# A change to a kernel

A Trainium2 kernel in raw Bass. Each change is traced through the code before it is run; then its result is given, and at the end why.

## The inputs

From the reference program:

~~~python
D_MODEL = 1024
BATCH = 1
SEQ = 256
DEPTH = 1
DEC_BATCH = 8
DEC_SEQ = 8
PAST_LEN = 2048
PAGE_SIZE = 128
HEAD_DIM = 64
N_Q_HEADS = 8
N_KV_HEADS = 2
GROUP = N_Q_HEADS // N_KV_HEADS
ATTN_WIDTH = N_Q_HEADS * HEAD_DIM
KV_WIDTH = N_KV_HEADS * HEAD_DIM
WINDOW = 128
ROPE_THETA = 500000.0
ROPE_DIM = HEAD_DIM // 4
CONV_WIDTH = D_MODEL - ATTN_WIDTH
CONV_K = 31
MIX_WIDTH = ATTN_WIDTH + CONV_WIDTH
IN_WIDTH = ATTN_WIDTH + 2 * KV_WIDTH + 2 * CONV_WIDTH
N_EXPERTS = 32
TOP_K = 4
D_FF = D_MODEL
SWIGLU_LIMIT = 7.0
SWIGLU_ALPHA = 1.702
MOE_BLOCK = 256
RMS_EPS = 1e-5
LN_EPS = 1e-5
kernel_name = "hymba_swa_sink_conformer_conv_moe_step"
_drawn_inputs = setup_inputs
def setup_inputs(seed: int = 0) -> dict:
    key = jax.random.key(seed)
    ks = jax.random.split(key, 24)
    f32 = jnp.float32
    nrm = lambda k, shape, s: jax.random.normal(k, shape, f32) * s
    return {
        "x_prompt": nrm(ks[0], (BATCH, SEQ, D_MODEL), 1.0),
        "x_sample": nrm(ks[1], (DEC_BATCH, DEC_SEQ, D_MODEL), 1.0),
        "cache_k": nrm(ks[2], (DEPTH, DEC_BATCH, WINDOW, N_KV_HEADS, HEAD_DIM), 1.0),
        "cache_v": nrm(ks[3], (DEPTH, DEC_BATCH, WINDOW, N_KV_HEADS, HEAD_DIM), 1.0),
        "state_conv": nrm(ks[4], (DEPTH, DEC_BATCH, CONV_K - 1, CONV_WIDTH), 0.5),
        "attn_norm_g": 1.0 + nrm(ks[5], (DEPTH, D_MODEL), 0.01),
        "w_in": nrm(ks[6], (DEPTH, D_MODEL, IN_WIDTH), D_MODEL ** -0.5),
        "attn_sinks": nrm(ks[7], (DEPTH, N_Q_HEADS), 0.5),
        "conv_w": nrm(ks[8], (DEPTH, CONV_K, CONV_WIDTH), CONV_K ** -0.5),
        "conv_b": nrm(ks[9], (DEPTH, CONV_WIDTH), 0.01),
        "conv_ln_g": 1.0 + nrm(ks[10], (DEPTH, CONV_WIDTH), 0.01),
        "conv_ln_b": nrm(ks[11], (DEPTH, CONV_WIDTH), 0.01),
        "w_out": nrm(ks[12], (DEPTH, MIX_WIDTH, D_MODEL), MIX_WIDTH ** -0.5),
        "ffn_norm_g": 1.0 + nrm(ks[13], (DEPTH, D_MODEL), 0.01),
        "router_w": nrm(ks[14], (DEPTH, D_MODEL, N_EXPERTS), D_MODEL ** -0.5),
        "router_b": nrm(ks[15], (DEPTH, N_EXPERTS), 0.01),
        "w1": nrm(ks[16], (DEPTH, N_EXPERTS, D_MODEL, 2 * D_FF), D_MODEL ** -0.5),
        "b1": nrm(ks[17], (DEPTH, N_EXPERTS, 2 * D_FF), 0.01),
        "w2": nrm(ks[18], (DEPTH, N_EXPERTS, D_FF, D_MODEL), D_FF ** -0.5),
        "b2": nrm(ks[19], (DEPTH, N_EXPERTS, D_MODEL), 0.01),
        "final_norm_g": 1.0 + nrm(ks[20], (D_MODEL,), 0.01),
    }
def setup_inputs(seed=0):
    import zlib
    import numpy as np
    out = dict(_drawn_inputs(seed))
    spreads = {}
    factors = {'attn_sinks': 8.0, 'b1': 8.0, 'b2': 8.0, 'final_norm_g': 5.882}
    for name, (base, spread) in spreads.items():
        noise = np.random.default_rng([zlib.crc32(name.encode()), seed]).standard_normal(out[name].shape)
        drawn = base * np.exp(spread * noise) if base else spread * noise
        out[name] = __import__('jax').numpy.asarray(drawn.astype(out[name].dtype))
    for name, factor in factors.items():
        out[name] = (out[name] * factor).astype(out[name].dtype)
    return out
~~~

## The kernel

This version passes the check below. Parts that the changes do not touch are left out, as marked.

~~~python
from contextlib import ExitStack
import concourse.bass as bass
from concourse import mybir
F32 = mybir.dt.float32
U32 = mybir.dt.uint32
I32 = mybir.dt.int32
ALU = mybir.AluOpType
ACT = mybir.ActivationFunctionType
AX = mybir.AxisListType
P = 128
D = 1024
KD = D // P
NT = 3
TOK = 320
TPAD = NT * P
PROMPT = 256
NB = 8
NS = 8
W = 128
HD = 64
G = 4
CW = 512
CJ = CW // P
TAPS = 31
CTX = TAPS - 1
E = 32
F = 1024
FT = F // P
SLOTS = 64
TOPK = 4
XB = 4
MAXB = 53
TRASH = 2 * TOK
EPS = 1e-5
LIMIT = 7.0
ALPHA = 1.702
C_ID, C_UP, C_ONE, C_ROT, C_IS = 0, 128, 256, 384, 512
C_IM = 640
C_IE = C_IM + MAXB
C_TK = C_IE + E
C_PAD = C_TK + NT
C_S1 = C_PAD + NT
C_S2 = C_S1 + 1
C_SG = C_S2 + 1
C_N = C_SG + G
A_COS, A_SIN = 0, TOK
A_CK = 2 * TOK
A_SK = A_CK + NT * 8
A_MP = A_SK + NT * 8
A_MS = A_MP + 2 * W
A_N = A_MS + 2 * 192
OUTS = 3 + 2 * (1 + NB) + 1 + NB
GROUPS = [(0, 4, 128, 0, 0), (1, 4, 128, 512, 1), (0, 4, 256, 1024, 2), (1, 4, 256, 2048, 4),
          (0, 2, 192, 3072, 6), (1, 2, 192, 3584, 7)]
def tables():
# ... lines 56 to 76 left out
    pos = np.concatenate([np.arange(PROMPT), np.tile(2048 + np.arange(NS), NB)]).astype(np.float32)
# ... lines 78 to 100 left out
def hybrid_step(nc, x_prompt, x_sample, cache_k, cache_v, state_conv, attn_norm_g, w_in, attn_sinks,
# ... lines 102 to 104 left out
    with ExitStack() as ctx:
        def sb(name, shape, dt=F32):
            return ctx.enter_context(nc.sbuf_tensor(name, shape, dt))
        def sem(name):
            return ctx.enter_context(nc.semaphore(name))
        def bc(ap, n):
            return ap.unsqueeze(len(ap.shape)).to_broadcast([*ap.shape, n])
        WA = sb("WA", [P, 16384])
        WB = sb("WB", [P, 16384])
# ... lines 114 to 138 left out
        SALL = c3
        C = sb("C", [P, C_N])
        ident = C[:, C_ID:C_ID + P]
        ones = C[:, C_ONE:C_ONE + P]
        X = sb("X", [P, NT, D])
        XT = sb("XT", [P, KD, TPAD])
        mixT = XT
        M1 = sb("M1", [P, 2752])
        A = M1[:, 0:A_N]
        kv = M1[:, 1344:2112].rearrange("p (i n) -> p i n", i=NT)
        sg = M1[:, 2112:2752].rearrange("p (j t) -> p j t", j=2)
        H = [M1[:, 0:1024], M1[:, 1024:2048]]
# ... lines 151 to 153 left out
        par = sb("par", [P, 28])
# ... lines 155 to 159 left out
        GT = M1[0:E, 2112:2112 + TPAD]
# ... lines 161 to 164 left out
        mx, nm, sd, rs, den = (small[:, 16 + 24 * n:40 + 24 * n].rearrange("p (g r) -> p g r", g=6) for n in range(5))
        cnt_i = sb("cnt_i", [1, 2 * E + 1], I32)
        gtab = sb("gtab", [SLOTS, MAXB], U32)
        stab = sb("stab", [P, MAXB], U32)
        wtab = sb("wtab", [P, MAXB])
        gcol = sb("gcol", [SLOTS, 1], U32)
        scol = sb("scol", [P, 1], U32)
        XTf = XT[:, :, :].rearrange("p k t -> p (k t)")
        Xf = X[:, :, :].rearrange("p i n -> p (i n)")
        lg = XTf[:, 0:96].rearrange("p (i e) -> p i e", i=NT)
        v8 = XTf[:, 96:120].rearrange("p (i k) -> p i k", i=NT)
# ... lines 176 to 178 left out
        gs = XTf[:, 144:147]
        mk = XTf[:, 148:160].rearrange("p (k i) -> p k i", k=TOPK)
        sk = XTf[:, 160:172].rearrange("p (k i) -> p k i", k=TOPK)
        oh = XTf[:, 192:576].rearrange("p (k i e) -> p k i e", k=TOPK, i=NT)
        tmp4 = XTf[:, 576:960].rearrange("p (k i e) -> p k i e", k=TOPK, i=NT)
        Mm = XTf[:, 960:1056].rearrange("p (i e) -> p i e", i=NT)
        Gg = XTf[:, 1056:1152].rearrange("p (i e) -> p i e", i=NT)
        rk = XTf[:, 1152:1248].rearrange("p (i e) -> p i e", i=NT)
        fl = XTf[:, 1248:1344].rearrange("p (i e) -> p i e", i=NT)
        bk = XTf[:, 1344:1440].rearrange("p (i e) -> p i e", i=NT)
        nb, inc, first, zero, cn = (XTf[:, 1440 + 32 * n:1472 + 32 * n] for n in range(5))
        ohm = XTf[:, 1600:1600 + 12 * MAXB].rearrange("p (k i m) -> p k i m", k=TOPK, i=NT)
        rhs = Xf[:, 0:24 * MAXB].rearrange("p (k i v m) -> p k i v m", k=TOPK, i=NT, v=2)
        ohs = Xf[:, 1280:2816].rearrange("p (k i s) -> p k i s", k=TOPK, i=NT)
        t1, inv, t2 = (XTf[:, 2300 + MAXB * n:2300 + MAXB * (n + 1)] for n in range(3))
        xg = Xf[0:SLOTS, 0:1024]
        xTe = Xf[:, 1024:1536]
        gate, lin = Xf[:, 1536:2048], Xf[:, 2048:2560]
        sig = Xf[:, 2560:3072]
        ysb = XTf[:, 0:512]
        swi = XTf[:, 512:1024]
        act_h = XTf[:, 1024:1536]
        hT = XTf[:, 1536:2048].rearrange("p (s h t) -> p s h t", s=4, h=2)
        sel = XTf[:, 2048:2304].rearrange("p (q s) -> p q s", q=4)
        fin = WA[:, 0:3072].rearrange("p (i n) -> p i n", i=NT)
        junk = WA[:, 3072:4096]
        gfin = WA[:, 4096:5120]
        b2_sb = WA[0:E, 5120:6144]
        PS = ctx.enter_context(nc.psum_tensor("PS", [P, 8, 512], F32))
        KVP = PS[:, 0:2, :].rearrange("p b n -> p (b n)")[:, 0:768].rearrange("p (i n) -> p i n", i=NT)
        consts_in, aconsts_in, x_in, rows_in = sem("consts_in"), sem("aconsts_in"), sem("x_in"), sem("rows_in")
        caches_in, late_in = sem("caches_in"), sem("late_in")
        ug_in = [sem("ug_in0"), sem("ug_in1")]
        kv_in, q_in, wout_in = sem("kv_in"), sem("q_in"), sem("wout_in")
        w1_in = [[sem(f"w1_in{u}{c}") for c in range(4)] for u in range(2)]
        w2_in = [sem("w2_in0"), sem("w2_in1")]
        tail_in = sem("tail_in")
        out_done, acc_init, y_out = sem("out_done"), sem("acc_init"), sem("y_out")
        h_out = [sem(f"h_out{i}") for i in range(NT)]
        names = ("pads early_tp par_ok st_ok pad_ok ssq_ok var_ok std_ok xn_ok xt_tp xt_v xt_a ug_done sg_ok a_ok "
                 "conv_ok kv_done kv_ok q_done q_ok rot_done rq_ok qT_ok krot_ok kT_tp kT_ok kc_tp kc_ok s_done s_evac nm_ok "
                 "exp_ok p_ok pt_done pt_ok o_done o_ok ln1 xc_ok sq_ok ln2 lnv_ok lns_ok z_ok mixc_ok "
                 "ct_tp ct_ok op_done x2_ok ssq2_ok var2_ok std2_ok h_ok h_tp hT_ok hT_used lg_done lgs_ok d_ok ge_ok m_ok g_ok rk_done an_ok "
                 "route_ok tab_done tab_ok gt_tp gt_ok vec act pool").split()
        S = {n: sem(n) for n in names}
        xg_ready, pool_step, xtp_ready, xT_ready = sem("xg_ready"), sem("pool_step"), sem("xtp_ready"), sem("xT_ready")
        gate_done, lin_done, g_ready, sig_ready = sem("gate_done"), sem("lin_done"), sem("g_ready"), sem("sig_ready")
        h_ready, htp_ready, hT_ready = sem("h_ready"), sem("htp_ready"), sem("hT_ready")
        yp_ready, y_ready, y_free, added = sem("yp_ready"), sem("y_ready"), sem("y_free"), sem("added")
        b1_in, vstep, turn, all_added, b2_in = (sem(n) for n in ("b1_in", "vstep", "turn", "all_added", "b2_in"))
        turned = sem("turned")
        fssq, fvar, fstd, b2_done, y_ok = sem("fssq"), sem("fvar"), sem("fstd"), sem("b2_done"), sem("y_ok")
        w1_v = w1.rearrange("l e (k p) n -> p (l e) k n", p=P)
        w2_v = w2.rearrange("l e (k p) n -> p (l e) k n", p=P)
        win_v = w_in[0].rearrange("(k p) n -> p k n", p=P)
        acc_t = acc_dram.rearrange("(i p h) n -> p i (h n)", p=P, h=2)
        nk_sv = nk_s[0].rearrange("b w h d -> b w (h d)")
        nv_sv = nv_s[0].rearrange("b w h d -> b w (h d)")
        def load_w1(eng, u, e, chunks=range(4)):
            for c in chunks:
                k0, n0 = 4 * (c % 2), F * (c // 2)
                src = w1_v[:, e, k0:k0 + 4, n0:n0 + F] if isinstance(e, int) else \
                    w1_v[:, bass.ds(e, 1), k0:k0 + 4, n0:n0 + F].rearrange("p o k n -> p (o k) n")
                eng.dma_start(w1buf[u][:, c], src).then_inc(w1_in[u][c], 16)
        def load_w2(eng, e):
            for c in range(2):
                src = w2_v[:, e, 4 * c:4 * c + 4, :] if isinstance(e, int) else \
                    w2_v[:, bass.ds(e, 1), 4 * c:4 * c + 4, :].rearrange("p o k n -> p (o k) n")
                eng.dma_start(w2buf[:, 4 * c:4 * c + 4, :], src).then_inc(w2_in[c], 16)
        def Hs(i):
            return H[i % 2]
        PT_ORDER = [(0, 0), (1, 0), (2, 0), (2, 1), (3, 0), (3, 1), (4, 0), (5, 0)]
        PT_BANK = [0, 1, 2, 3, 4, 3, 6, 7]
        PT_N = len(PT_ORDER)
        def pt_moves(n):
            g, kb = PT_ORDER[n]
            o, b = GROUPS[g][3], PT_BANK[n]
            if g < 4:
                return [(SALL[:, o + 512 * kb:o + 512 * kb + 512], PS[:, b, :])]
            return [(SALL[:, o:o + 256], PS[:, b, 0:256]), (SALL[0:64, o + 256:o + 512], PS[0:64, b, 256:512])]
        OB = [(1, 3), (4, 5), (0, 2)]
        BB = [(0, 1), (2, 4), (5, 6)]
        block = ctx.enter_context(nc.Block())
        @block.sync
        def _(sp):
            sp.dma_start(X[:, 0:2, :], x_prompt[0].rearrange("(i p) n -> p i n", p=P)).then_inc(x_in, 16)
            sp.dma_start(X[0:64, 2, :], x_sample.rearrange("b t n -> (b t) n")).then_inc(x_in, 16)
            for n in range(2):
                for o in (768, 1280):
                    o += 256 * n
                    sp.dma_start(win[:, :, o:o + 256], win_v[:, :, o:o + 256]).then_inc(ug_in[n], 16)
            sp.dma_start(win[:, :, 512:768], win_v[:, :, 512:768]).then_inc(kv_in, 16)
            sp.dma_start(win[:, :, 0:512], win_v[:, :, 0:512]).then_inc(q_in, 16)
            load_w1(sp, 0, 0, range(2))
            sp.wait_ge(S["q_done"], 4)
            load_w1(sp, 1, 1, range(3))
            sp.wait_ge(S["conv_ok"], CJ)
            sp.wait_ge(S["ct_tp"], 2)
            for h in range(2):
                sp.dma_start(wout[64 * h:64 * h + 64, 0:G, :],
                             w_out[0, 256 * h:256 * h + 256, :].rearrange("(g d) n -> d g n", g=G)).then_inc(wout_in, 16)
            sp.dma_start(wout[:, G:KD, :], w_out[0, 512:1024, :].rearrange("(j p) n -> p j n", p=P)).then_inc(wout_in, 16)
            sp.wait_ge(S["o_done"], 6)
            sp.wait_ge(S["mixc_ok"], CJ)
            load_w1(sp, 0, 0, range(2, 4))
            load_w1(sp, 1, 1, range(3, 4))
            sp.wait_ge(S["op_done"], NT)
            load_w2(sp, 0)
            sp.wait_ge(S["tab_ok"], 6)
            with sp.Fori(0, E // 2 - 1) as i:
                for u in range(2):
                    end = sp.value_load(cnt_i[0:1, bass.ds(2 * i + (E + u + 1), 1)], min_val=1, max_val=MAXB - 1)
                    sp.wait_ge(lin_done, end)
                    load_w1(sp, u, 2 * i + u + 2)
                    sp.wait_ge(yp_ready, end)
                    load_w2(sp, 2 * i + u + 1)
            end = sp.value_load(cnt_i[0:1, 2 * E - 1:2 * E], min_val=1, max_val=MAXB - 1)
            sp.wait_ge(lin_done, end)
            sp.wait_ge(yp_ready, end)
            load_w2(sp, E - 1)
            sp.dma_start(gfin, final_norm_g.partition_broadcast(P)).then_inc(tail_in, 16)
            sp.dma_start(b2_sb, b2[0]).then_inc(b2_in, 16)
            sp.wait_ge(all_added, 1)
            sp.dma_start(fin, acc_t).then_inc(tail_in, 16)
            for i in range(NT):
                sp.wait_ge(y_ok, i + 1)
                if i < 2:
                    sp.dma_start(y_prompt[0, P * i:P * i + P, :], fin[:, i, :]).then_inc(y_out, 16)
                else:
                    sp.dma_start(y_sample.rearrange("b t n -> (b t) n"), fin[0:64, i, :]).then_inc(y_out, 16)
            sp.wait_ge(y_out, 16 * NT)
        @block.scalar
        def _(act):
            step = [0]
            def own(ins):
                step[0] += 1
                ins.then_inc(S["act"], 1)
                act.wait_ge(S["act"], step[0])
# ... lines 317 to 342 left out
            act.wait_ge(S["early_tp"], 1)
            act.copy(par[:, :], PS[:, 7, 0:28]).then_inc(S["par_ok"], 1)
            act.copy(cwT[:, :, :], PS[:, 7, 32:32 + CJ * TAPS].rearrange("p (j t) -> p j t", j=CJ)).then_inc(S["par_ok"], 1)
            for j in range(CJ):
# ... lines 347 to 350 left out
            for k in range(1, KD, 2):
                act.wait_ge(S["xt_tp"], k + 1)
                act.activation(XT[:, k, :], PS[:, k, 0:TPAD], ACT.Copy, scale=par[:, k:k + 1]).then_inc(S["xt_a"], 1)
            for j in range(CJ):
                act.wait_ge(S["ug_done"], j + 1)
# ... lines 356 to 384 left out
            for j in range(CJ):
                act.wait_ge(S["z_ok"], j + 1)
                act.activation(mixT[:, G + j, 0:TOK], yc[:, j, :], ACT.Silu, scale=par[:, 20 + j:21 + j],
                               bias=par[:, 24 + j:25 + j]).then_inc(S["mixc_ok"], 1)
            for n in range(PT_N):
                act.wait_ge(S["pt_done"], n + 2 if n in (2, 4) else n + 1)
# ... lines 391 to 394 left out
                act.wait_ge(S["x2_ok"], 2 * i + 2)
                act.activation(junk2, X[:, i, :], ACT.Square, accum_out=ssq[:, i:i + 1]).then_inc(S["ssq2_ok"], 1)
                act.wait_ge(S["var2_ok"], i + 1)
                act.activation(std[:, i:i + 1], var[:, i:i + 1], ACT.Sqrt).then_inc(S["std2_ok"], 1)
            act.wait_ge(S["d_ok"], 1)
            act.activation(ge, ge, ACT.Exp).then_inc(S["ge_ok"], 1)
            act.wait_ge(S["gt_tp"], 1)
            act.copy(GT[:, :], PS[0:E, 5, 0:TPAD]).then_inc(S["gt_ok"], 1)
            act.wait_ge(S["tab_ok"], 6)
            total = act.value_load(cnt_i[0:1, 2 * E:2 * E + 1], min_val=E, max_val=MAXB - 1)
            with act.Fori(0, total) as m:
                act.wait_ge(g_ready, m + 1)
                act.activation(sig, gate, ACT.Sigmoid, scale=ALPHA).then_inc(sig_ready, 1)
                for c in range(2):
                    act.wait_ge(htp_ready, 2 * m + c + 1)
                    act.copy(hT[:, 2 * c:2 * c + 2], PS[:, 4 + c, 0:256].rearrange("p (s h t) -> p s h t", s=2, h=2))\
                        .then_inc(hT_ready, 1)
                act.wait_ge(y_free, m + 1)
                act.wait_ge(yp_ready, m + 1)
                act.activation(ysb, PS[:, 3, :], ACT.Copy, scale=wtab[:, bass.ds(m, 1)]).then_inc(y_ready, 1)
            for i in range(NT):
                act.wait_ge(fssq, 2 * i + 2)
# ... lines 417 to 420 left out
        def _(pe):
            mm = nc.tensor.matmul
            tp = nc.tensor.transpose
            def router(i):
                pe.wait_ge(S["h_ok"], i + 1)
                if i == 1:
                    pe.wait_ge(S["x2_ok"], 2)
                pair = [6, 7]
                if i:
                    pe.wait_ge(S["hT_ok"], i)
                for k in range(KD):
                    last = nc.tensor.transpose(PS[:, pair[k // 4], P * (k % 4):P * (k % 4) + P], Hs(i)[:, P * k:P * k + P], ident)
                last.then_inc(S["h_tp"], 1)
                pe.wait_ge(S["hT_ok"], i + 1)
                if i == 0:
                    pe.wait_ge(late_in, 32)
                    pe.wait_ge(S["x2_ok"], 2)
                for k in range(KD):
                    last = nc.tensor.matmul(PS[:, 1, E * i:E * i + E], hTr[:, k, :], rw[:, k, :], start=(k == 0), stop=(k == KD - 1))
                last.then_inc(S["lg_done"], 1)
            pe.wait_ge(consts_in, 16)
            pe.wait_ge(rows_in, 16 * 7)
            tp(PS[:, 7, 0:28], par_rows, ident[0:28, 0:28])
            for j in range(CJ):
                tp(PS[:, 7, 32 + TAPS * j:32 + TAPS * (j + 1)], cw_rows[:, P * j:P * j + P], ident[0:TAPS, 0:TAPS])
            for j in range(CJ):
                for q in range(2):
                    o = 256 * (j % 2) + 120 * q
                    last = tp(PS[:, 5 + j // 2, o:o + 120], st_rows[:, q, P * j:P * j + P], ident[0:120, 0:120])
            last.then_inc(S["early_tp"], 1)
            pe.wait_ge(S["xn_ok"], NT)
            for k in range(KD):
                if k == 4:
                    pe.wait_ge(S["st_ok"], CJ)
                    pe.wait_ge(S["par_ok"], 2)
                for i in range(NT):
                    last = tp(PS[:, k, P * i:P * i + P], xn[:, i, P * k:P * k + P], ident)
                last.then_inc(S["xt_tp"], 1)
            pe.wait_ge(S["xt_v"], KD // 2)
            pe.wait_ge(S["xt_a"], KD // 2)
            for j in range(CJ):
                if j % 2 == 0:
                    pe.wait_ge(ug_in[j // 2], 32)
                for n, o in enumerate((768, 1280)):
                    for k in range(KD):
                        last = mm(PS[:, 2 * j + n, 0:TOK], win[:, k, o + P * j:o + P * j + P], XT[:, k, 0:TOK],
                                  start=(k == 0), stop=(k == KD - 1))
# ... lines 468 to 534 left out
            for j in range(CJ):
                pe.wait_ge(S["sq_ok"], j + 1)
                mm(PS[:, 5, 0:TOK], ones, sg[:, j % 2, :], start=(j == 0), stop=(j == CJ - 1)).then_inc(S["ln2"], 1)
            def turn_p(n):
                g, kb = PT_ORDER[n]
                _, R, K, o, _ = GROUPS[g]
# ... lines 541 to 552 left out
                last.then_inc(S["pt_done"], 1)
            def values(n, bank, first_kb, last_kb):
                g, kb = PT_ORDER[n]
                h, o = GROUPS[g][0], GROUPS[g][3]
                hp = slice(64 * h, 64 * h + 64)
                pe.wait_ge(S["pt_ok"], n + 1)
                return mm(PS[hp, bank, :], kv[:, kb, P + 64 * h:P + 64 * h + 64], SALL[:, o + 512 * kb:o + 512 * kb + 512],
                          start=first_kb, stop=last_kb)
# ... lines 561 to 592 left out
            for i in range(NT):
                for n in range(2):
                    for k in range(KD):
                        last = mm(PS[:, OB[i][n], :], mixT[:, k, P * i:P * i + P], wout[:, k, 512 * n:512 * n + 512],
                                  start=(k == 0), stop=(k == KD - 1))
                last.then_inc(S["op_done"], 1)
                if i >= 1:
# ... lines 600 to 610 left out
            for i in range(NT):
                last = tp(PS[0:E, 5, P * i:P * i + P], Gg[:, i, :], ident)
            last.then_inc(S["gt_tp"], 1)
            pe.wait_ge(S["route_ok"], 1)
            for n in range(TOPK * NT):
                k, i = n // NT, n % NT
                last = mm(PS[:, 1, 0:2 * MAXB], ohs[:, k, i, :], rhs[:, k, i, :, :].rearrange("p v m -> p (v m)"),
                          start=(n == 0), stop=(n == TOPK * NT - 1))
            last.then_inc(S["tab_done"], 1)
            pe.wait_ge(S["tab_ok"], 6)
            pe.wait_ge(b1_in, 16)
            with pe.Fori(0, E // 2) as i:
                for u in range(2):
                    nblk = pe.value_load(cnt_i[0:1, bass.ds(2 * i + u, 1)], min_val=1, max_val=XB + 1)
                    at = pe.value_load(cnt_i[0:1, bass.ds(E + 2 * i + u, 1)], min_val=0, max_val=MAXB - 2)
                    with pe.Fori(0, nblk) as b:
                        m = at + b
                        pe.wait_ge(xg_ready, 16 * m + 16)
                        pe.sem_inc(turned, 1)
                        for k in range(KD):
                            last = tp(PS[:, 0, SLOTS * k:SLOTS * k + SLOTS], xg[:, P * k:P * k + P], ident[0:SLOTS, 0:SLOTS])
                        last.then_inc(xtp_ready, 1)
                        pe.wait_ge(xT_ready, m + 1)
                        for s, done in ((0, gate_done), (1, lin_done)):
                            for n in range(2):
                                mm(PS[64 * n:64 * n + 64, 1 + s, :], sel[:, 2 * s + n, :], b1q[:, :], start=True, stop=False)
                            for k in range(KD):
                                c = 2 * s + k // 4
                                if k % 4 == 0:
                                    pe.wait_ge(w1_in[u][c], 16 * i + 16)
                                for n in range(2):
                                    last = mm(PS[64 * n:64 * n + 64, 1 + s, :], xTe[:, SLOTS * k:SLOTS * k + SLOTS],
                                              w1buf[u][:, c, k % 4, 512 * n:512 * n + 512], start=False, stop=(k == KD - 1))
                            last.then_inc(done, 1)
                        for c in range(2):
                            pe.wait_ge(h_ready, 2 * m + c + 1)
                            for s in range(2):
                                o = P * (2 * c + s)
                                last = tp(PS[:, 4 + c, P * s:P * s + P], act_h[:, o:o + P], ident)
                            last.then_inc(htp_ready, 1)
                        for c in range(2):
                            pe.wait_ge(w2_in[c], 16 * (2 * i + u) + 16)
                        for s in range(4):
                            if s % 2 == 0:
                                pe.wait_ge(hT_ready, 2 * m + s // 2 + 1)
                            for h in range(2):
                                for n in range(2):
                                    last = mm(PS[64 * n:64 * n + 64, 3, :], hT[:, s, h, :], w2buf[:, 4 * h + s, 512 * n:512 * n + 512],
                                              start=(s == 0 and h == 0), stop=(s == 3 and h == 1))
                        last.then_inc(yp_ready, 1)
            pe.wait_ge(S["gt_ok"], 1)
            pe.wait_ge(b2_in, 16)
# ... lines 663 to 667 left out
        def _(dve):
            v = nc.vector
            step = [0]
            def own(ins):
                step[0] += 1
                ins.then_inc(S["vec"], 1)
                dve.wait_ge(S["vec"], step[0])
# ... lines 675 to 684 left out
            for k in range(0, KD, 2):
                dve.wait_ge(S["xt_tp"], k + 1)
                v.tensor_scalar(XT[:, k, :], PS[:, k, 0:TPAD], par[:, k:k + 1], None, ALU.mult).then_inc(S["xt_v"], 1)
            dve.wait_ge(caches_in, 16 * 3)
            for n in range(4):
# ... lines 690 to 697 left out
            ys = yc[:, :, PROMPT:TOK].rearrange("p j (b t) -> p j b t", b=NB)
            def gated(j):
                dve.wait_ge(S["sg_ok"], j + 1)
                v.tensor_tensor(aP[:, j, CTX:CTX + PROMPT], PS[:, 2 * j, 0:PROMPT], sg[:, j % 2, 0:PROMPT], ALU.mult)
                v.tensor_tensor(aS[:, j, :, CTX:CTX + NS], PS[:, 2 * j, PROMPT:TOK].rearrange("p (b t) -> p b t", b=NB),
                                sg[:, j % 2, PROMPT:TOK].rearrange("p (b t) -> p b t", b=NB), ALU.mult).then_inc(S["a_ok"], 1)
# ... lines 704 to 759 left out
            for g, (h, R, K, o, bank) in enumerate(GROUPS):
# ... lines 761 to 763 left out
                own(v.reciprocal(den[:, g, 0:R], den[:, g, 0:R]))
                v.tensor_tensor(s, s, bc(den[:, g, 0:R], K), ALU.mult).then_inc(S["p_ok"], 1)
            for n, bank in enumerate((0, 2)):
                dve.wait_ge(S["o_done"], 2 * n + 2)
# ... lines 768 to 773 left out
            dve.wait_ge(out_done, 16 * OUTS)
            def finish_rows(i):
                for n in range(2):
                    v.tensor_tensor(X[:, i, 512 * n:512 * n + 512], PS[:, OB[i][n], :], X[:, i, 512 * n:512 * n + 512], ALU.add)\
                        .then_inc(S["x2_ok"], 1)
                dve.wait_ge(S["ssq2_ok"], i + 1)
                v.tensor_scalar(var[:, i:i + 1], ssq[:, i:i + 1], 1.0 / D, EPS, ALU.mult, ALU.add).then_inc(S["var2_ok"], 1)
                dve.wait_ge(S["std2_ok"], i + 1)
                own(v.reciprocal(rstd[:, i:i + 1], std[:, i:i + 1]))
                if i == 2:
                    dve.wait_ge(h_out[0], 16)
                    dve.wait_ge(S["h_tp"], 1)
                v.tensor_scalar(Hs(i), X[:, i, :], rstd[:, i:i + 1], None, ALU.mult).then_inc(S["h_ok"], 1)
            def turn_rows(i):
                dve.wait_ge(S["h_tp"], i + 1)
                if i:
                    dve.wait_ge(S["lg_done"], i)
                v.tensor_tensor(hTr[:, :, :], PS[:, 6:8, :].rearrange("p b (k t) -> p (b k) t", k=4), bc(par[:, 8:16], P), ALU.mult)\
                    .then_inc(S["hT_ok"], 1)
# ... lines 793 to 805 left out
            step[0] += 1
            v.tensor_tensor(ge, v8[:, :, 0:TOPK], v8[:, :, 0:1].to_broadcast([P, NT, TOPK]), ALU.subtract).then_inc(S["d_ok"], 1)
            dve.wait_ge(S["vec"], step[0])
            own(v.tensor_copy(idf, i8[:, :, 0:TOPK]))
# ... lines 810 to 833 left out
            for b in range(2, XB + 1):
                v.scalar_tensor_tensor(fl, rk, float(SLOTS * b), fl, ALU.is_ge, ALU.add).then_inc(S["vec"], 1)
                v.scalar_tensor_tensor(nb, cn, float(SLOTS * b), nb, ALU.is_gt, ALU.add).then_inc(S["vec"], 1)
                step[0] += 2
                dve.wait_ge(S["vec"], step[0])
            own(v.tensor_tensor_scan(inc, nb, zero, 0.0, ALU.add, ALU.add))
            own(v.tensor_tensor(first, inc, nb, ALU.subtract))
            v.tensor_copy(cnt_i[0:1, 0:E], nb[0:1, :]).then_inc(S["tab_ok"], 1)
            v.tensor_copy(cnt_i[0:1, E:2 * E], first[0:1, :]).then_inc(S["tab_ok"], 1)
            v.tensor_copy(cnt_i[0:1, 2 * E:2 * E + 1], inc[0:1, E - 1:E]).then_inc(S["tab_ok"], 1)
            v.tensor_tensor(bk, fl, first.unsqueeze(1).to_broadcast([P, NT, E]), ALU.add)
            own(v.scalar_tensor_tensor(rk, fl, -float(SLOTS), rk, ALU.mult, ALU.add))
# ... lines 846 to 848 left out
            own(v.tensor_reduce(mk, tmp4[:, :, :, :], AX.X, ALU.add))
            for k in range(TOPK):
                last = v.tensor_tensor(tmp4[:, k], oh[:, k], rk, ALU.mult)
            own(last)
            v.tensor_reduce(sk, tmp4[:, :, :, :], AX.X, ALU.add)
            own(v.tensor_tensor(mk, mk, C[:, C_PAD:C_PAD + NT].unsqueeze(1).to_broadcast([P, TOPK, NT]), ALU.add))
            dve.wait_ge(acc_init, 16 * NT)
            for k in range(TOPK):
                v.tensor_tensor(ohm[:, k], C[:, C_IM:C_IM + MAXB].unsqueeze(1).to_broadcast([P, NT, MAXB]), bc(mk[:, k, :], MAXB),
                                ALU.is_equal)
                last = v.tensor_tensor(ohs[:, k], C[:, C_IS:C_IS + P].unsqueeze(1).to_broadcast([P, NT, P]), bc(sk[:, k, :], P),
                                       ALU.is_equal)
            own(last)
            for k in range(TOPK):
                v.tensor_tensor(rhs[:, k, :, 0, :], ohm[:, k], bc(C[:, C_TK:C_TK + NT], MAXB), ALU.mult)
                last = v.tensor_tensor(rhs[:, k, :, 1, :], ohm[:, k], bc(ge[:, :, k], MAXB), ALU.mult)
            last.then_inc(S["route_ok"], 1)
            dve.wait_ge(S["tab_done"], 1)
            v.tensor_copy(wtab[:, :], PS[:, 1, MAXB:2 * MAXB]).then_inc(S["tab_ok"], 1)
            own(v.tensor_copy(t1, PS[:, 1, 0:MAXB]))
            v.tensor_scalar(inv, t1, 0.0, C[:, C_S1:C_S1 + 1], ALU.is_equal, ALU.mult)
            v.tensor_scalar(gtab[:, :], t1[0:SLOTS], -1.0, 0.0, ALU.add, ALU.max).then_inc(S["tab_ok"], 1)
            own(v.tensor_scalar(t2, t1, 2.0, C[:, C_S2:C_S2 + 1], ALU.mult, ALU.add))
            v.tensor_tensor(stab[:, :], t2, inv, ALU.add).then_inc(S["tab_ok"], 1)
            dve.wait_ge(S["tab_ok"], 6)
            with dve.Fori(0, E) as e:
                nblk = dve.value_load(cnt_i[0:1, bass.ds(e, 1)], min_val=1, max_val=XB + 1)
                at = dve.value_load(cnt_i[0:1, bass.ds(E + e, 1)], min_val=0, max_val=MAXB - 2)
                with dve.Fori(0, nblk) as b:
                    m = at + b
                    v.tensor_copy(sel, bc(C[:, bass.ds(4 * e + C_ID, 4)], SLOTS))
                    dve.wait_ge(xtp_ready, m + 1)
                    v.tensor_tensor(xTe.rearrange("p (k s) -> p k s", k=KD), PS[:, 0, :].rearrange("p (k s) -> p k s", k=KD),
                                    bc(par[:, 8:16], SLOTS), ALU.mult).then_inc(xT_ready, 1)
                    dve.wait_ge(gate_done, m + 1)
                    v.tensor_scalar(gate, PS[:, 1, :], LIMIT, None, ALU.min).then_inc(g_ready, 1)
                    dve.wait_ge(sig_ready, m + 1)
                    v.tensor_tensor(swi, gate, sig, ALU.mult).then_inc(vstep, 1)
                    dve.wait_ge(lin_done, m + 1)
                    for c in range(2):
                        o = slice(256 * c, 256 * c + 256)
                        v.tensor_scalar(lin[:, o], PS[:, 2, o], LIMIT, -LIMIT, ALU.min, ALU.max).then_inc(vstep, 1)
                    for c in range(2):
                        o = slice(256 * c, 256 * c + 256)
                        dve.wait_ge(vstep, 3 * m + c + 2)
                        v.scalar_tensor_tensor(act_h[:, o], lin[:, o], 1.0, swi[:, o], ALU.add, ALU.mult).then_inc(h_ready, 1)
            dve.wait_ge(tail_in, 32)
            for i in range(NT):
                dve.wait_ge(b2_done, i + 1)
                for n in range(2):
                    f = fin[:, i, 512 * n:512 * n + 512]
                    v.tensor_tensor(f, PS[:, BB[i][n], :], f, ALU.add).then_inc(fssq, 1)
                dve.wait_ge(fvar, 2 * i + 1)
                v.tensor_scalar(var[:, i:i + 1], ssq[:, i:i + 1], 1.0 / D, EPS, ALU.mult, ALU.add).then_inc(fvar, 1)
                dve.wait_ge(fstd, i + 1)
                own(v.reciprocal(rstd[:, i:i + 1], std[:, i:i + 1]))
                v.scalar_tensor_tensor(fin[:, i, :], fin[:, i, :], rstd[:, i:i + 1], gfin, ALU.mult, ALU.mult).then_inc(y_ok, 1)
        @block.gpsimd
        def _(pool):
# ... lines 908 to 944 left out
            pool.wait_ge(out_done, 16 * OUTS)
            pool.sem_inc(turn, 1)
            for i in range(NT):
                pool.wait_ge(S["x2_ok"], 2 * i + 2)
                pool.dma_start(acc_t[:, i, :], X[:, i, :]).then_inc(acc_init, 16)
                pool.wait_ge(S["h_ok"], i + 1)
                pool.dma_start(h_dram[P * i:P * i + P, :], Hs(i)).then_inc(h_out[i], 16)
            pool.wait_ge(S["tab_ok"], 6)
            for i in range(NT):
                pool.wait_ge(h_out[i], 16)
            pool.wait_ge(acc_init, 16 * NT)
            total = pool.value_load(cnt_i[0:1, 2 * E:2 * E + 1], min_val=E, max_val=MAXB - 1)
            hmax = pool.to_reg(TPAD - 1)
            amax = pool.to_reg(2 * TPAD - 1)
            def gather(m):
                g.indirect_dma_start(out=xg, out_offset=None, in_=h_dram[:, :],
                                     in_offset=bass.IndirectOffsetOnAxis(ap=gcol[:, 0:1], axis=0),
                                     bounds_check=hmax, oob_is_err=True).then_inc(xg_ready, 16)
            pool.sem_inc(y_free, 1)
            g.tensor_copy(gcol[:, :], gtab[:, 0:1]).then_inc(turn, 1)
            pool.wait_ge(turn, 2)
            gather(0)
            with pool.Fori(0, total) as m:
                pool.wait_ge(xg_ready, 16 * m + 16)
                pool.wait_ge(xtp_ready, m + 1)
                pool.sem_inc(turn, 1)
                g.tensor_copy(gcol[:, :], gtab[:, bass.ds(m + 1, 1)]).then_inc(turn, 1)
                g.tensor_copy(scol[:, :], stab[:, bass.ds(m, 1)]).then_inc(turn, 1)
                pool.wait_ge(turn, 3 * m + 5)
                pool.sem_inc(pool_step, 1)
                gather(m + 1)
                pool.wait_ge(y_ready, m + 1)
                pool.sem_inc(pool_step, 1)
                g.indirect_dma_start(out=acc_dram[:, :], out_offset=bass.IndirectOffsetOnAxis(ap=scol[:, 0:1], axis=0),
                                     in_=ysb, in_offset=None, bounds_check=amax, oob_is_err=True,
                                     compute_op=ALU.add).then_inc(added, 16)
                pool.wait_ge(added, 16 * m + 16)
                pool.sem_inc(y_free, 1)
            pool.wait_ge(xg_ready, 16 * total + 16)
            pool.sem_inc(all_added, 1)
_INS = ["x_prompt", "x_sample", "cache_k", "cache_v", "state_conv", "attn_norm_g", "w_in", "attn_sinks",
        "conv_w", "conv_b", "conv_ln_g", "conv_ln_b", "w_out", "ffn_norm_g", "router_w", "router_b",
        "w1", "b1", "w2", "b2", "final_norm_g"]
_OUTS = [(1, PROMPT, D), (NB, NS, D), (1, 1, W, 2, HD), (1, 1, W, 2, HD), (1, 1, CTX, CW),
         (1, NB, W, 2, HD), (1, NB, W, 2, HD), (1, NB, CTX, CW)]
def kernel(**inputs):
    import numpy as _np
    import concourse.bacc as _bacc
# ... lines 993 to 997 left out
    for name, a in [*((n, inputs[n]) for n in _INS), ("consts", consts), ("aconsts", aconsts)]:
        a = _np.ascontiguousarray(a)
        arrays[f"in_{name}_dram"] = a
        args.append(nc.dram_tensor(f"in_{name}_dram", a.shape, _mybir.dt.from_np(a.dtype), kind="ExternalInput").ap())
    for i, shape in enumerate(_OUTS):
        args.append(nc.dram_tensor(f"out_{i}_dram", shape, F32, kind="ExternalOutput").ap())
    args.append(nc.dram_tensor("h_rows", (TPAD, D), F32, kind="Internal").ap())
    args.append(nc.dram_tensor("acc_rows", (2 * TPAD, D // 2), F32, kind="Internal").ap())
# ... lines 1006 to 1009 left out
~~~

## The check

Each version is built for the chip and then run in the instruction-level simulator with its race detector on. The run must end, and the outputs must be finite and agree with the reference within bounds. A version can fail by a data race, a semaphore race, a deadlock, NaN or inf, wrong values, a read of memory that it has not written, or a refusal by the build. The simulator fills memory that was never written with NaN and refuses most reads of bytes that still belong to an earlier tile.

## Change 1, to the kernel above

~~~diff
--- before.py
+++ after.py
@@ -29,7 +29,7 @@
 SLOTS = 64
 TOPK = 4
 XB = 4
-MAXB = 53
+MAXB = 54
 TRASH = 2 * TOK
 EPS = 1e-5
 LIMIT = 7.0
@@ -189,7 +189,7 @@
         nb, inc, first, zero, cn = (XTf[:, 1440 + 32 * n:1472 + 32 * n] for n in range(5))
         ohm = XTf[:, 1600:1600 + 12 * MAXB].rearrange("p (k i m) -> p k i m", k=TOPK, i=NT)
         rhs = Xf[:, 0:24 * MAXB].rearrange("p (k i v m) -> p k i v m", k=TOPK, i=NT, v=2)
-        ohs = Xf[:, 1280:2816].rearrange("p (k i s) -> p k i s", k=TOPK, i=NT)
+        ohs = Xf[:, 1296:2832].rearrange("p (k i s) -> p k i s", k=TOPK, i=NT)
         t1, inv, t2 = (XTf[:, 2300 + MAXB * n:2300 + MAXB * (n + 1)] for n in range(3))
         xg = Xf[0:SLOTS, 0:1024]
         xTe = Xf[:, 1024:1536]
@@ -224,7 +224,7 @@
         xg_ready, pool_step, xtp_ready, xT_ready = sem("xg_ready"), sem("pool_step"), sem("xtp_ready"), sem("xT_ready")
         gate_done, lin_done, g_ready, sig_ready = sem("gate_done"), sem("lin_done"), sem("g_ready"), sem("sig_ready")
         h_ready, htp_ready, hT_ready = sem("h_ready"), sem("htp_ready"), sem("hT_ready")
-        yp_ready, y_ready, y_free, added = sem("yp_ready"), sem("y_ready"), sem("y_free"), sem("added")
+        sel_ready, yp_ready, y_ready, y_free, added = sem("sel_ready"), sem("yp_ready"), sem("y_ready"), sem("y_free"), sem("added")
         b1_in, vstep, turn, all_added, b2_in = (sem(n) for n in ("b1_in", "vstep", "turn", "all_added", "b2_in"))
         turned = sem("turned")
         fssq, fvar, fstd, b2_done, y_ok = sem("fssq"), sem("fvar"), sem("fstd"), sem("b2_done"), sem("y_ok")
@@ -287,12 +287,12 @@
             sp.wait_ge(S["tab_ok"], 6)
             with sp.Fori(0, E // 2 - 1) as i:
                 for u in range(2):
-                    end = sp.value_load(cnt_i[0:1, bass.ds(2 * i + (E + u + 1), 1)], min_val=1, max_val=MAXB - 1)
+                    end = sp.value_load(cnt_i[0:1, bass.ds(2 * i + (E + u + 1), 1)], min_val=1, max_val=MAXB - 2)
                     sp.wait_ge(lin_done, end)
                     load_w1(sp, u, 2 * i + u + 2)
                     sp.wait_ge(yp_ready, end)
                     load_w2(sp, 2 * i + u + 1)
-            end = sp.value_load(cnt_i[0:1, 2 * E - 1:2 * E], min_val=1, max_val=MAXB - 1)
+            end = sp.value_load(cnt_i[0:1, 2 * E - 1:2 * E], min_val=1, max_val=MAXB - 2)
             sp.wait_ge(lin_done, end)
             sp.wait_ge(yp_ready, end)
             load_w2(sp, E - 1)
@@ -401,7 +401,7 @@
             act.wait_ge(S["gt_tp"], 1)
             act.copy(GT[:, :], PS[0:E, 5, 0:TPAD]).then_inc(S["gt_ok"], 1)
             act.wait_ge(S["tab_ok"], 6)
-            total = act.value_load(cnt_i[0:1, 2 * E:2 * E + 1], min_val=E, max_val=MAXB - 1)
+            total = act.value_load(cnt_i[0:1, 2 * E:2 * E + 1], min_val=E, max_val=MAXB - 2)
             with act.Fori(0, total) as m:
                 act.wait_ge(g_ready, m + 1)
                 act.activation(sig, gate, ACT.Sigmoid, scale=ALPHA).then_inc(sig_ready, 1)
@@ -438,6 +438,10 @@
                 for k in range(KD):
                     last = nc.tensor.matmul(PS[:, 1, E * i:E * i + E], hTr[:, k, :], rw[:, k, :], start=(k == 0), stop=(k == KD - 1))
                 last.then_inc(S["lg_done"], 1)
+            def turn_x():
+                for k in range(KD):
+                    last = tp(PS[:, 0, SLOTS * k:SLOTS * k + SLOTS], xg[:, P * k:P * k + P], ident[0:SLOTS, 0:SLOTS])
+                last.then_inc(xtp_ready, 1)
             pe.wait_ge(consts_in, 16)
             pe.wait_ge(rows_in, 16 * 7)
             tp(PS[:, 7, 0:28], par_rows, ident[0:28, 0:28])
@@ -619,18 +623,19 @@
             last.then_inc(S["tab_done"], 1)
             pe.wait_ge(S["tab_ok"], 6)
             pe.wait_ge(b1_in, 16)
+            pe.wait_ge(xg_ready, 16)
+            turn_x()
             with pe.Fori(0, E // 2) as i:
                 for u in range(2):
                     nblk = pe.value_load(cnt_i[0:1, bass.ds(2 * i + u, 1)], min_val=1, max_val=XB + 1)
-                    at = pe.value_load(cnt_i[0:1, bass.ds(E + 2 * i + u, 1)], min_val=0, max_val=MAXB - 2)
+                    at = pe.value_load(cnt_i[0:1, bass.ds(E + 2 * i + u, 1)], min_val=0, max_val=MAXB - 3)
                     with pe.Fori(0, nblk) as b:
                         m = at + b
-                        pe.wait_ge(xg_ready, 16 * m + 16)
+                        pe.wait_ge(xT_ready, m + 1)
+                        pe.wait_ge(xg_ready, 16 * m + 32)
                         pe.sem_inc(turned, 1)
-                        for k in range(KD):
-                            last = tp(PS[:, 0, SLOTS * k:SLOTS * k + SLOTS], xg[:, P * k:P * k + P], ident[0:SLOTS, 0:SLOTS])
-                        last.then_inc(xtp_ready, 1)
-                        pe.wait_ge(xT_ready, m + 1)
+                        turn_x()
+                        pe.wait_ge(sel_ready, m + 1)
                         for s, done in ((0, gate_done), (1, lin_done)):
                             for n in range(2):
                                 mm(PS[64 * n:64 * n + 64, 1 + s, :], sel[:, 2 * s + n, :], b1q[:, :], start=True, stop=False)
@@ -871,15 +876,17 @@
             own(v.tensor_scalar(t2, t1, 2.0, C[:, C_S2:C_S2 + 1], ALU.mult, ALU.add))
             v.tensor_tensor(stab[:, :], t2, inv, ALU.add).then_inc(S["tab_ok"], 1)
             dve.wait_ge(S["tab_ok"], 6)
+            def gain_x():
+                v.tensor_tensor(xTe.rearrange("p (k s) -> p k s", k=KD), PS[:, 0, :].rearrange("p (k s) -> p k s", k=KD),
+                                bc(par[:, 8:16], SLOTS), ALU.mult).then_inc(xT_ready, 1)
+            dve.wait_ge(xtp_ready, 1)
+            gain_x()
             with dve.Fori(0, E) as e:
                 nblk = dve.value_load(cnt_i[0:1, bass.ds(e, 1)], min_val=1, max_val=XB + 1)
-                at = dve.value_load(cnt_i[0:1, bass.ds(E + e, 1)], min_val=0, max_val=MAXB - 2)
+                at = dve.value_load(cnt_i[0:1, bass.ds(E + e, 1)], min_val=0, max_val=MAXB - 3)
                 with dve.Fori(0, nblk) as b:
                     m = at + b
-                    v.tensor_copy(sel, bc(C[:, bass.ds(4 * e + C_ID, 4)], SLOTS))
-                    dve.wait_ge(xtp_ready, m + 1)
-                    v.tensor_tensor(xTe.rearrange("p (k s) -> p k s", k=KD), PS[:, 0, :].rearrange("p (k s) -> p k s", k=KD),
-                                    bc(par[:, 8:16], SLOTS), ALU.mult).then_inc(xT_ready, 1)
+                    v.tensor_copy(sel, bc(C[:, bass.ds(4 * e + C_ID, 4)], SLOTS)).then_inc(sel_ready, 1)
                     dve.wait_ge(gate_done, m + 1)
                     v.tensor_scalar(gate, PS[:, 1, :], LIMIT, None, ALU.min).then_inc(g_ready, 1)
                     dve.wait_ge(sig_ready, m + 1)
@@ -892,6 +899,8 @@
                         o = slice(256 * c, 256 * c + 256)
                         dve.wait_ge(vstep, 3 * m + c + 2)
                         v.scalar_tensor_tensor(act_h[:, o], lin[:, o], 1.0, swi[:, o], ALU.add, ALU.mult).then_inc(h_ready, 1)
+                    dve.wait_ge(xtp_ready, m + 2)
+                    gain_x()
             dve.wait_ge(tail_in, 32)
             for i in range(NT):
                 dve.wait_ge(b2_done, i + 1)
@@ -953,7 +962,7 @@
             for i in range(NT):
                 pool.wait_ge(h_out[i], 16)
             pool.wait_ge(acc_init, 16 * NT)
-            total = pool.value_load(cnt_i[0:1, 2 * E:2 * E + 1], min_val=E, max_val=MAXB - 1)
+            total = pool.value_load(cnt_i[0:1, 2 * E:2 * E + 1], min_val=E, max_val=MAXB - 2)
             hmax = pool.to_reg(TPAD - 1)
             amax = pool.to_reg(2 * TPAD - 1)
             def gather(m):
@@ -961,18 +970,23 @@
                                      in_offset=bass.IndirectOffsetOnAxis(ap=gcol[:, 0:1], axis=0),
                                      bounds_check=hmax, oob_is_err=True).then_inc(xg_ready, 16)
             pool.sem_inc(y_free, 1)
-            g.tensor_copy(gcol[:, :], gtab[:, 0:1]).then_inc(turn, 1)
-            pool.wait_ge(turn, 2)
-            gather(0)
+            for m in range(2):
+                if m:
+                    pool.wait_ge(xg_ready, 16)
+                    pool.wait_ge(xtp_ready, 1)
+                g.tensor_copy(gcol[:, :], gtab[:, m:m + 1]).then_inc(turn, 1)
+                pool.wait_ge(turn, m + 2)
+                gather(m)
             with pool.Fori(0, total) as m:
-                pool.wait_ge(xg_ready, 16 * m + 16)
-                pool.wait_ge(xtp_ready, m + 1)
+                pool.wait_ge(xg_ready, 16 * m + 32)
+                pool.wait_ge(xtp_ready, m + 2)
                 pool.sem_inc(turn, 1)
-                g.tensor_copy(gcol[:, :], gtab[:, bass.ds(m + 1, 1)]).then_inc(turn, 1)
-                g.tensor_copy(scol[:, :], stab[:, bass.ds(m, 1)]).then_inc(turn, 1)
+                g.tensor_copy(gcol[:, :], gtab[:, bass.ds(m + 2, 1)]).then_inc(turn, 1)
                 pool.wait_ge(turn, 3 * m + 5)
                 pool.sem_inc(pool_step, 1)
-                gather(m + 1)
+                gather(m + 2)
+                g.tensor_copy(scol[:, :], stab[:, bass.ds(m, 1)]).then_inc(turn, 1)
+                pool.wait_ge(turn, 3 * m + 6)
                 pool.wait_ge(y_ready, m + 1)
                 pool.sem_inc(pool_step, 1)
                 g.indirect_dma_start(out=acc_dram[:, :], out_offset=bass.IndirectOffsetOnAxis(ap=scol[:, 0:1], axis=0),
@@ -980,7 +994,7 @@
                                      compute_op=ALU.add).then_inc(added, 16)
                 pool.wait_ge(added, 16 * m + 16)
                 pool.sem_inc(y_free, 1)
-            pool.wait_ge(xg_ready, 16 * total + 16)
+            pool.wait_ge(xg_ready, 16 * total + 32)
             pool.sem_inc(all_added, 1)
 _INS = ["x_prompt", "x_sample", "cache_k", "cache_v", "state_conv", "attn_norm_g", "w_in", "attn_sinks",
         "conv_w", "conv_b", "conv_ln_g", "conv_ln_b", "w_out", "ffn_norm_g", "router_w", "router_b",
~~~

### Trace

1. The hunks, in order.
- MAXB 53 to 54: widens `C`, `gtab`, `stab`, `wtab`, `ohm`, `rhs`, `t1/inv/t2`.
- `ohs` moves to Xf[1296:2832].
- New semaphore `sel_ready`.
- Bounds of `value_load` on SP, ACT, PE, DVE and Pool drop by one relative to MAXB.
- PE: `turn_x()` (bank 0, `xtp_ready`) runs once before the loops, then in block m turns block m+1. It waits for `xT_ready` m+1 and `xg_ready` 16m+32, and `sel_ready` is awaited before the bias matmuls.
- DVE: `gain_x()` (reads bank 0, writes `xTe`, `xT_ready`) runs once before the loops, then at the end of each block behind `xtp_ready` m+2.
- Pool: two gathers before the loop, `gather(m + 2)` inside, `scol` copied later, new `turn` values, last wait 16·total+32.

2. Do the widened views collide? `rhs` takes 24·54 = 1296 columns, so it ends where `ohs` starts. `ohs` has 4·3·128 = 1536 columns and ends at 2832 of 3072. `ohm` is 1600 to 2248. `t1/inv/t2` end at 2300+162 = 2462 of XT's 3072. The table matmul writes 108 columns of bank 1, which is legal. The tables of `C` are left out. SBUF growth is a few columns in four tensors, too little to need a sum.

3. Does the block bound still hold? The largest total was 53-1 = 52 and is now 54-2 = 52. The largest `at` was 51 and is now 54-3 = 51. Pool's last trip has m = 51 at most and reads `gtab` column 53, the last of 54. Unused columns have t1 = 0, so `gtab` is max(-1, 0) = 0 and the extra gathers fetch row 0. In bounds and written.

4. `turn` by hand. It is 1 after the earlier `sem_inc`. Prologue: copy gives 2, wait 2; copy gives 3, wait 3. Trip 0: `sem_inc` 4, copy 5, wait 5, `scol` copy 6, wait 6. Trip 1: 7, 8, 9. Trip 10: 34, 35 (3·10+5), 36. No other increment can meet these waits.

5. Can `gcol` or `xg` be overwritten early? In the prologue, the second copy follows `xg_ready` 16 and `xtp_ready` 1, so gather 0 has landed and PE has read it. In trip m, Pool waits for 16m+32, that is gathers 0 to m+1, and for `xtp_ready` m+2, the turn of block m+1. Only then does it rewrite `gcol` and `xg`. `scol` is rewritten after `added` 16m of the previous trip. Gathers number total+2, matching 16·total+32. One gather is in flight at a time, so the shared semaphore does not mix completions.

6. Could the longer lookahead deadlock? PE in block m needs gather m+1, which Pool issues in trip m-1 before `y_ready` m is awaited. For m = 0 the prologue issues gather 1 once PE's first `turn_x` has incremented. DVE's wait for `xtp_ready` m+2 follows a turn that PE issues before the gate matmuls of m. PE's `sel_ready` m+1 is given at the top of DVE's block m, without depending on PE's block m. No cycle appears.

7. `xTe`: `gain_x` at the end of block m overwrites what the gate and lin matmuls of m read. DVE has passed `lin_done` m+1, and matmuls complete in order, so those reads are over. PE reads the new contents only after `xT_ready` m+2 in the next block. The first write to Xf[1024:1536] follows `tab_ok` 6, hence `tab_done`, so PE's reads of `rhs` and `ohs` are over as well.

8. `sel`: its write in block m follows DVE's `lin_done` m wait of the previous block. Its first write overlaps `ohm` and four columns of `t1`. Their readers are earlier DVE instructions, and waits through `tab_ok` 6 and the completed `gain_x` chain lie between. PE waits for `sel_ready` m+1. Covered.

9. Banks 1 and 2: PE overwrites them in block m after `xT_ready` m+1, given after DVE's waits on `vstep` 3m for block m-1 and after `sig_ready` covers the gate read. Those reads are finished.

10. Bank 0 inside the loop: PE's `turn_x` of block m+1 waits for `xT_ready` m+1, so the read by the previous gain is over. The middle trips hold.

11. What happens to bank 0 after the last trip? With m = total-1, PE turns block `total` into bank 0 (`xtp_ready` total+1). DVE reads it at the end of the block: `dve.wait_ge(xtp_ready, m + 2)`, `gain_x()`, `xT_ready` total+1. Formerly the last read of bank 0 belonged to block total-1, and PE awaited it before its gate matmuls. Now no printed line awaits `xT_ready` total+1.

12. Who writes bank 0 next? `BB = [(0, 1), (2, 4), (5, 6)]`, and the DVE tail adds `PS[:, BB[i][n], :]` after `b2_done`; PE therefore puts the b2 product into bank 0 first. Those PE lines are left out but unchanged, following `pe.wait_ge(S["gt_ok"], 1)` and `pe.wait_ge(b2_in, 16)`. `gt_ok` dates from before the loop. `b2_in` follows SP's waits for `end`, the start of the last expert, so it says nothing of the last block.

13. Is there an indirect order? PE's last waits are `h_ready` 2m+2 and `hT_ready` 2m+2. `h_ready` comes from the `scalar_tensor_tensor` that DVE issues before the last `gain_x`; `hT_ready` descends from it through PE and ACT. `all_added` descends from `y_ready` and the gathers, also without the last gain. DVE increments nothing else after that gain until `b2_done` is met. The final down matmuls give time, but time is no order. The Trainium skill's PSUM page says a TensorE write and a VectorE read on the same bank and quadrant are not arbitrated and need a semaphore guard.

14. The remaining tail: banks 1, 2, 4 and 5 had their last reads awaited through `h_ready` and `hT_ready`, and bank 6 through `hT_ok`; bank 3, whose last ACT read is not awaited by PE, is absent from `BB`. Bank 0 was safe on the old order only.

15. Forecast: the steady loop, counts and bounds hold. The surplus lookahead gain leaves a DVE read of bank 0 unordered with PE's b2 write on every run. The discarded `xTe` is never used, so values would likely stay right; the first failure expected is a data race on PSUM bank 0. The residual doubt is the unseen b2 lines and whether the detector needs actual overlap.

Verdict before the run: it fails with a data race (chance of passing: 13 in 100).

### Result

The version failed with a data race.

~~~text
PsumBankConflict: PSUM bank conflict (core 0): PE WRITE(PS) and the earlier DVE READ(PS) both use PSUM bank 0, partitions 0-31, and nothing orders them: the earlier instruction is DVE instruction #697 and engine PE is only synchronized with DVE instructions through #696.
Prior Instruction I-2114 : DVE TensorTensor wait:S[xtp_ready]>=R[DVE_tmp_2111] out=[dt.float32@X_set+1024:[[3072, 128], [1, 512]]] in=[dt.float32@PS_set:[[4096, 128], [1, 512]], dt.float32@par_set+8:[[28, 128], [1, 8], [0, 64]]] op=AluOpType.mult  update:S[xT_ready]++1
Current Instruction I-1234 :  PE Matmult wait:S[b2_in]>=16 out=[dt.float32@PS_set:[[4096, 128], [1, 512]]] in=[dt.float32@WA_set+5120:[[16384, 32], [1, 512]], dt.float32@M1_set+2112:[[2752, 32], [1, 128]]] start_tensor_calc=True stop_tensor_calc=True tile_size=(32, 128) tile_position=(0, 0) 
~~~

## Trying a fix

Steps 11 to 13 found this: PE Matmult I-1234 behind `b2_in` writes bank 0, while DVE #697, I-2114, is the last `gain_x` read, and PE knows DVE only through #696. The repair needs PE to await `xT_ready` total+1, after the loops where the surplus turn ends.

~~~diff
--- before.py
+++ after.py
@@ -665,4 +665,6 @@
                         last.then_inc(yp_ready, 1)
             pe.wait_ge(S["gt_ok"], 1)
+            total = pe.value_load(cnt_i[0:1, 2 * E:2 * E + 1], min_val=E, max_val=MAXB - 2)
+            pe.wait_ge(xT_ready, total + 1)
             pe.wait_ge(b2_in, 16)
             for i in range(NT):
~~~

One gain before the loops and one per block give `xT_ready` exactly total+1, so the new wait is reachable and covers the last read of bank 0. That gain needs only PE's already issued turn, so no cycle forms. `cnt_i` was awaited through `tab_ok`, and no later increment can disturb the wait. The surplus gathers are awaited by Pool. The residual risks are one more PE register load and a fault in the left-out tail lines that the first message hid. Chance of passing: 88 in 100.

The patched version passed the check.

The pass confirms that awaiting `xT_ready` total+1 orders the last gain before the tail's matmuls, and the simulator reported no second fault; the patched version was not run on a chip. The patch cures the fault. The surplus turn and gain stay, as does the lookahead. All PE work after the new wait is held until the last gain is done. The printed code shows no second place to mend.

## Why change 1 failed

The rule that decides the case comes from the Trainium skill's PSUM page: accesses by two engines to one bank and quadrant need an order, reads included. Before the change, PE awaited every gain through `xT_ready` m+1 ahead of its gate matmuls. An overlap on the chip would raise `PSUM_COLLISION`. Sixteen down matmuls stand between, but no wait excludes an overlap; the change was not run on a chip.

The trace in hindsight. The forecast was right, and steps 11 to 13 decided it. Step 8 is wrong in one clause: it names a completed `gain_x` chain before the first write of `sel`, but DVE awaits no gain there. The order after the readers of `ohm` and `t1` rests on `tab_ok` 6, so its conclusion holds. Recounted: views end at 1296, 2832, 2248 and 2462; `turn` in trip 10 is 34, 35, 36; the greatest `gtab` column is 53; gathers number total+2. Step 12 inferred the b2 write from `BB` because the PE lines are left out; the message confirms it by its operands and the `b2_in` wait. Step 15's doubt about the detector is settled: it reported a missing order, "nothing orders them". The patched version passed with the steady loop unchanged, which supports steps 4 to 10 in the simulator only.

To carry over. When a software-pipelined loop gains a surplus last stage, find each PSUM bank and quadrant that stage still accesses at the end of the final trip, and check that every later access to it by another engine is ordered after that one, by its semaphore or by another chain of waits.
